# Attention tail: slot count for the softmax reciprocals, and the point at which the output-row accounting frees a row

A Trainium2 kernel in Tile, reviewed for correctness before it was run.

## The reference

~~~python
import math
import jax, jax.numpy as jnp
from jax import lax
import numpy as np
D_MODEL = 1024
BATCH = 1
SEQ = 1024
DEPTH = 1
DA_HEADS = 4
DA_QK_DIM = 64
DA_V_DIM = 2 * DA_QK_DIM
DA_QK_WIDTH = DA_HEADS * 2 * DA_QK_DIM
DA_WIDTH = DA_HEADS * DA_V_DIM
DN_HEADS = 4
DN_K_DIM = 128
DN_V_DIM = 128
DN_WIDTH = DN_HEADS * DN_V_DIM
DN_QKV_WIDTH = DN_HEADS * (2 * DN_K_DIM + DN_V_DIM)
CONV_WIDTH = 4
CHUNK = 64
MIX_WIDTH = DA_WIDTH + DN_WIDTH
D_FF = 4 * D_MODEL
Q_BLOCK = 128
EPS = 1e-6
IN_WIDTH = 2 * DA_QK_WIDTH + DA_WIDTH + DN_QKV_WIDTH + DN_WIDTH + 2 * DN_HEADS
SPLIT_1 = DA_QK_WIDTH
SPLIT_2 = SPLIT_1 + DA_QK_WIDTH
SPLIT_3 = SPLIT_2 + DA_WIDTH
SPLIT_4 = SPLIT_3 + DN_QKV_WIDTH
SPLIT_5 = SPLIT_4 + DN_WIDTH
SPLIT_6 = SPLIT_5 + DN_HEADS
kernel_name = "hymba_diffattn_gdn_sqrelu"
def rms_norm(x, w):
    xf = x.astype(jnp.float32)
    y = xf * lax.rsqrt(jnp.mean(xf * xf, axis=-1, keepdims=True) + EPS)
    return (y * w.astype(jnp.float32)).astype(x.dtype)
def l2_norm(x):
    xf = x.astype(jnp.float32)
    return xf * lax.rsqrt(jnp.sum(xf * xf, axis=-1, keepdims=True) + EPS)
def diff_attention(q, k, v, lam):
    B, S = q.shape[0], q.shape[1]
    nb = S // Q_BLOCK
    scale = DA_QK_DIM ** -0.5
    k_pos = jnp.arange(S)
    q_blocks = jnp.moveaxis(q.reshape(B, nb, Q_BLOCK, DA_HEADS, 2, DA_QK_DIM), 1, 0)
    starts = jnp.arange(nb) * Q_BLOCK
    def block(args):
        qb, start = args
        s = jnp.einsum('bqhcd,bkhcd->bhcqk', qb, k,
                       preferred_element_type=jnp.float32) * scale
        causal = (start + jnp.arange(Q_BLOCK))[:, None] >= k_pos[None, :]
        s = jnp.where(causal, s, jnp.finfo(jnp.float32).min)
        p = jax.nn.softmax(s, axis=-1)
        a = p[:, :, 0] - lam * p[:, :, 1]
        return jnp.einsum('bhqk,bkhe->bqhe', a.astype(v.dtype), v)
    out = lax.map(block, (q_blocks, starts))
    return jnp.moveaxis(out, 0, 1).reshape(B, S, DA_HEADS, DA_V_DIM)
def causal_conv_silu(x, w):
    C = x.shape[-1]
    y = lax.conv_general_dilated(
        x, w[:, None, :].astype(x.dtype), window_strides=(1,),
        padding=[(CONV_WIDTH - 1, 0)], dimension_numbers=('NWC', 'WIO', 'NWC'),
        feature_group_count=C)
    return jax.nn.silu(y)
def gated_delta_rule(q, k, v, g, beta):
    B, S, H, Dk = k.shape
    Dv = v.shape[-1]
    n = S // CHUNK
    def chunks(t):
        t = jnp.moveaxis(t.astype(jnp.float32), 2, 1)
        return t.reshape((B, H, n, CHUNK) + t.shape[3:])
    q, k, v, g, beta = (chunks(q * Dk ** -0.5), chunks(k), chunks(v), chunks(g), chunks(beta))
    g = jnp.cumsum(g, axis=-1)
    tri = jnp.tril(jnp.ones((CHUNK, CHUNK), dtype=bool))
    strict = jnp.tril(jnp.ones((CHUNK, CHUNK), dtype=bool), -1)
    gdiff = g[..., :, None] - g[..., None, :]
    decay = jnp.where(tri, jnp.exp(jnp.where(tri, gdiff, 0.0)), 0.0)
    k_beta = k * beta[..., None]
    v_beta = v * beta[..., None]
    Lmat = jnp.where(strict, jnp.einsum('bhncd,bhnjd->bhncj', k_beta, k) * decay, 0.0)
    rhs = jnp.concatenate([v_beta, k_beta * jnp.exp(g)[..., None]], axis=-1)
    sol = lax.linalg.triangular_solve(Lmat, rhs, left_side=True, lower=True, unit_diagonal=True)
    u, w = sol[..., :Dv], sol[..., Dv:]
    qk = jnp.where(tri, jnp.einsum('bhncd,bhnjd->bhncj', q, k) * decay, 0.0)
    xs = tuple(jnp.moveaxis(t, 2, 0) for t in (q, k, u, w, qk, g))
    def step(state, inp):
        q_c, k_c, u_c, w_c, qk_c, g_c = inp
        v_new = u_c - jnp.einsum('bhcd,bhde->bhce', w_c, state)
        o = (jnp.einsum('bhcd,bhde->bhce', q_c * jnp.exp(g_c)[..., None], state)
             + jnp.einsum('bhcj,bhje->bhce', qk_c, v_new))
        g_last = g_c[..., -1]
        k_dec = k_c * jnp.exp(g_last[..., None] - g_c)[..., None]
        state = state * jnp.exp(g_last)[..., None, None] + jnp.einsum('bhcd,bhce->bhde', k_dec, v_new)
        return state, o
    state0 = jnp.zeros((B, H, Dk, Dv), jnp.float32)
    _, o = lax.scan(step, state0, xs)
    o = jnp.moveaxis(o, 0, 2).reshape(B, H, S, Dv)
    return jnp.moveaxis(o, 1, 2)
def setup_inputs(seed: int = 0) -> dict:
    key = jax.random.key(seed)
    ks = jax.random.split(key, 20)
    f32 = jnp.float32
    nrm = lambda k, shape, s: jax.random.normal(k, shape, f32) * s
    dt = jnp.exp(jax.random.uniform(ks[12], (DEPTH, DN_HEADS), f32, math.log(1e-3), math.log(1e-1)))
    return {
        "x": jax.random.normal(ks[0], (BATCH, SEQ, D_MODEL), f32),
        "norm1_w": 1.0 + nrm(ks[1], (DEPTH, D_MODEL), 0.02),
        "w_in": nrm(ks[2], (DEPTH, D_MODEL, IN_WIDTH), D_MODEL ** -0.5),
        "lambda_q1": nrm(ks[3], (DEPTH, DA_QK_DIM), 0.1),
        "lambda_k1": nrm(ks[4], (DEPTH, DA_QK_DIM), 0.1),
        "lambda_q2": nrm(ks[5], (DEPTH, DA_QK_DIM), 0.1),
        "lambda_k2": nrm(ks[6], (DEPTH, DA_QK_DIM), 0.1),
        "q_norm_w": 1.0 + nrm(ks[7], (DEPTH, DA_QK_DIM), 0.02),
        "k_norm_w": 1.0 + nrm(ks[8], (DEPTH, DA_QK_DIM), 0.02),
        "da_out_norm_w": 1.0 + nrm(ks[9], (DEPTH, DA_V_DIM), 0.02),
        "conv_w": nrm(ks[10], (DEPTH, CONV_WIDTH, DN_QKV_WIDTH), CONV_WIDTH ** -0.5),
        "A_log": jnp.log(jax.random.uniform(ks[11], (DEPTH, DN_HEADS), f32, 1.0, 16.0)),
        "dt_bias": dt + jnp.log(-jnp.expm1(-dt)),
        "dn_out_norm_w": 1.0 + nrm(ks[13], (DEPTH, DN_V_DIM), 0.02),
        "w_out": nrm(ks[14], (DEPTH, MIX_WIDTH, D_MODEL), MIX_WIDTH ** -0.5),
        "norm2_w": 1.0 + nrm(ks[15], (DEPTH, D_MODEL), 0.02),
        "w_up": nrm(ks[16], (DEPTH, D_MODEL, D_FF), D_MODEL ** -0.5),
        "w_down": nrm(ks[17], (DEPTH, D_FF, D_MODEL), D_FF ** -0.5),
    }
def reference(x, norm1_w, w_in, lambda_q1, lambda_k1, lambda_q2, lambda_k2, q_norm_w, k_norm_w,
              da_out_norm_w, conv_w, A_log, dt_bias, dn_out_norm_w, w_out, norm2_w, w_up, w_down):
    B, S = x.shape[0], x.shape[1]
    for l in range(DEPTH):
        h = rms_norm(x, norm1_w[l])
        proj = h @ w_in[l]
        da_q, da_k, da_v, dn_qkv, dn_z, dn_a, dn_b = jnp.split(
            proj, [SPLIT_1, SPLIT_2, SPLIT_3, SPLIT_4, SPLIT_5, SPLIT_6], axis=-1)
        da_q = rms_norm(da_q.reshape(B, S, DA_HEADS, 2, DA_QK_DIM), q_norm_w[l])
        da_k = rms_norm(da_k.reshape(B, S, DA_HEADS, 2, DA_QK_DIM), k_norm_w[l])
        da_v = da_v.reshape(B, S, DA_HEADS, DA_V_DIM)
        lam_init = 0.8 - 0.6 * math.exp(-0.3 * l)
        lam = (jnp.exp(jnp.sum(lambda_q1[l].astype(jnp.float32) * lambda_k1[l].astype(jnp.float32)))
               - jnp.exp(jnp.sum(lambda_q2[l].astype(jnp.float32) * lambda_k2[l].astype(jnp.float32)))
               + lam_init)
        da_o = diff_attention(da_q, da_k, da_v, lam)
        da_o = rms_norm(da_o, da_out_norm_w[l]) * (1.0 - lam_init)
        dn_qkv = causal_conv_silu(dn_qkv, conv_w[l])
        dn_q, dn_k, dn_v = jnp.split(dn_qkv, [DN_HEADS * DN_K_DIM, 2 * DN_HEADS * DN_K_DIM], axis=-1)
        dn_q = l2_norm(dn_q.reshape(B, S, DN_HEADS, DN_K_DIM))
        dn_k = l2_norm(dn_k.reshape(B, S, DN_HEADS, DN_K_DIM))
        dn_v = dn_v.reshape(B, S, DN_HEADS, DN_V_DIM)
        beta = jax.nn.sigmoid(dn_b.astype(jnp.float32))
        g = -jnp.exp(A_log[l].astype(jnp.float32)) * jax.nn.softplus(
            dn_a.astype(jnp.float32) + dt_bias[l].astype(jnp.float32))
        dn_o = gated_delta_rule(dn_q, dn_k, dn_v, g, beta).astype(x.dtype)
        dn_o = rms_norm(dn_o, dn_out_norm_w[l]) * jax.nn.silu(dn_z.reshape(B, S, DN_HEADS, DN_V_DIM))
        mix = jnp.concatenate([da_o.reshape(B, S, DA_WIDTH), dn_o.reshape(B, S, DN_WIDTH)], axis=-1)
        x = x + mix @ w_out[l]
        h = rms_norm(x, norm2_w[l])
        x = x + jnp.square(jax.nn.relu(h @ w_up[l])) @ w_down[l]
    return x
_drawn_inputs = setup_inputs
def setup_inputs(seed=0):
    import zlib
    import numpy as np
    out = dict(_drawn_inputs(seed))
    spreads = {}
    factors = {'lambda_q1': 4.156,
     'lambda_k1': 3.019,
     'lambda_q2': 8.0,
     'q_norm_w': 5.334,
     'k_norm_w': 5.876,
     'da_out_norm_w': 5.063,
     'dn_out_norm_w': 7.342,
     'norm2_w': 3.504}
    for name, (base, spread) in spreads.items():
        noise = np.random.default_rng([zlib.crc32(name.encode()), seed]).standard_normal(out[name].shape)
        drawn = base * np.exp(spread * noise) if base else spread * noise
        out[name] = __import__('jax').numpy.asarray(drawn.astype(out[name].dtype))
    for name, factor in factors.items():
        out[name] = (out[name] * factor).astype(out[name].dtype)
    return out
~~~

## The kernel before

This version deadlocked:

~~~text
DeadlockException: Deadlock detected!
Tile ri_6967 (needed by I-6973, InstReciprocal from kernel.py::1134) is waiting for a slot of tag 'ri' (without tag= or offset=, a tile's tag is its name) of pool 'ap' (bufs=4); all of that tag's slots are held by ri_6728, ri_6759, ri_6882, ri_6929.
Tile mx_7074 (needed by I-7081, InstDMACopy from kernel.py::1239) is waiting for a slot of tag 'mx' (without tag= or offset=, a tile's tag is its name) of pool 'ax' (bufs=2); all of that tag's slots are held by mx_6815, mx_6956.
Tile ps_at_7023 (needed by I-7024, InstMatmult from kernel.py::1173) is waiting for a slot of tag 'px0' of pool 'px' (bufs=1); all of that tag's slots are held by ps_at_7010.
If the tiles on a line above must be live at the same time, raise bufs= for their tag or give some of them another tag.
  line 1867, in kernel: with _tile.TileContext(nc, schedule_with_timeline_sim=True) as tc:
~~~

Parts that the change does not touch are left out, as marked.

~~~python
import math
from contextlib import ExitStack
import concourse.bass as bass
import concourse.tile as tile
from concourse import mybir
from concourse.masks import make_identity
from concourse._compat import with_exitstack
F32 = mybir.dt.float32
F32R = mybir.dt.float32r
BF16 = mybir.dt.bfloat16
AF = mybir.ActivationFunctionType
ALU = mybir.AluOpType
AX = mybir.AxisListType
PSUM = bass.MemoryType.PSUM
DRAM = bass.MemoryType.DRAM
P = 128
SEQ = 1024
DM = 1024
KB = DM // P
NT = SEQ // P
HEADS = 4
DQK = 64
FF = 4096
EPS = 1e-6
LAM_INIT = 0.8 - 0.6 * math.exp(0.0)
UC = 260
SCAN_START = 18000.0
AHEAD = 2
# ... lines 29 to 32 left out
class Interleave:
    HOP = 180.0
# ... lines 35 to 133 left out
STORE = "G", 590.0, 2400.0
# ... lines 135 to 143 left out
):
    nc = tc.nc
    V, S, G, T = nc.vector, nc.scalar, nc.gpsimd, nc.tensor
# ... lines 147 to 150 left out
    const = ctx.enter_context(tc.tile_pool(name="const", bufs=1))
    dram = ctx.enter_context(tc.tile_pool(name="dram", bufs=1, space=DRAM))
    hpool = ctx.enter_context(tc.tile_pool(name="hpool", bufs=1))
    wctx = ctx.enter_context(ExitStack())
    wpool = wctx.enter_context(tc.tile_pool(name="wpool", bufs=1, side="right"))
    whpool = wctx.enter_context(tc.tile_pool(name="whpool", bufs=1, side="right"))
    FORMS = {"wraw": (wpool, [P, 2 * UC], F32, 2), "wL0": (wpool, [P, KB * UC], F32R, 1),
# ... lines 158 to 161 left out
    def laid(tag):
# ... lines 163 to 165 left out
        return pool.tile(shape, dt, tag=tag, name=tag, bufs=bufs)
# ... lines 167 to 170 left out
    for tag in ("wraw", "wL0", 0, 1, 2, "wL1", "padL", "wH0", "nss", "nr", "nrt", 3, "wH1", "padH"):
        if tag in FORMS:
            ahead[tag] = laid(tag)
        elif tag in range(4):
            smalls.append((wpool, whpool)[tag // 3].tile([P, 32], F32, name=f"small{tag}"))
        else:
            (wpool if tag == "padL" else whpool).tile([P, 8 if tag == "padL" else 80], F32, name=tag)
    zg_d = dram.tile([NT, P, 512], F32, name="zg_d")
    park_d = dram.tile([HEADS, NT, P, 5, P], F32, name="park_d")
    mixn_d = dram.tile([NT, P, 512], F32, name="mixn_d")
    mixa_d = dram.tile([NT, P, 256], F32, name="mixa_d")
    fsx_d = dram.tile([P, 1024], F32, name="fsx_d")
    fsg_d = dram.tile([P, 1024], F32, name="fsg_d")
    qk_d = dram.tile([2, 2, NT, P, 2, 2 * P], F32, name="qk_d")
    v_d = dram.tile([2, NT, P, 2, P], F32, name="v_d")
    acc_d = dram.tile([NT, P, DM], F32, name="acc_d")
    ud = {i: dram.tile([FF // 512, P, 2, 512], F32, name=f"ud{i}") for i in range(1, 8)}
    hH = hpool.tile([P, KB, SEQ], F32R, name="hH")
    hL = hpool.tile([P, KB, SEQ], F32R, name="hL")
# ... lines 190 to 216 left out
    ident = const.tile([P, P], F32, name="ident")
    make_identity(nc, ident)
    neghalf = const.tile([P, 32], F32, name="neghalf")
    V.memset(neghalf, -0.5)
    poshalf = const.tile([P, 4], F32, name="poshalf")
    V.memset(poshalf, 0.5)
    def rstd(o, ss, scale, eps, pool, tag, n):
        t = pool.tile([P, n], F32, tag=tag, name=tag) if pool else laid(tag)
# ... lines 225 to 241 left out
    pj = pctx.enter_context(tc.tile_pool(name="pj", bufs=2, space=PSUM))
    p1ctx = ctx.enter_context(ExitStack())
    ph = p1ctx.enter_context(tc.tile_pool(name="ph", bufs=2, space=PSUM, side="right"))
    pm = p1ctx.enter_context(tc.tile_pool(name="pm", bufs=2, space=PSUM, side="right"))
    pt_ = p1ctx.enter_context(tc.tile_pool(name="pt_", bufs=2, space=PSUM, side="right"))
    spctx = ExitStack()
    sp = spctx.enter_context(tc.tile_pool(name="sp", bufs=1, reuse_waits="tile"))
    gpctx = ExitStack()
    gp = gpctx.enter_context(tc.tile_pool(name="gp", bufs=1))
    n1ctx = ExitStack()
    n1 = n1ctx.enter_context(tc.tile_pool(name="n1", bufs=1, side="right"))
    ab = const.tile([P, NT, 8], F32, name="ab")
    def z_unit():
        ops = [staged(t).rearrange("p (k c) -> p k c", k=KB) for t in ("wH", "wL")]
        raws = []
        for k in range(0, KB, 2):
            raw = n1.tile([P, 2 * UC], F32, tag="wraw", name="wraw", bufs=8)
# ... lines 259 to 261 left out
    w1c = n1.tile([P, KB], F32, name="w1c")
    nc.scalar.dma_start(w1c, w1_cols)
    cuts = (slice(0, 4), slice(4, 8))
    def load_xT(tb, parts=1):
        xTs[tb] = n1.tile([P, KB, P], F32, tag="xT", name="xT", bufs=6)
# ... lines 267 to 269 left out
    def load_x(tb):
        xts[tb] = n1.tile([P, DM], F32, tag="xt", name="xt", bufs=5)
# ... lines 272 to 284 left out
    dnw4 = n1.tile([P, 4, P], F32, name="dnw4")
# ... lines 286 to 294 left out
    def z_mm(tb, u, pool=pj, tag="pj", mid=None, at=2):
        ps = pool.tile([P, 512], F32, tag=tag, name="ps_z")
# ... lines 297 to 305 left out
    def z_raw(tb, u, pool, tag, mid=None, at=2):
        ps = pool.tile([P, 512], F32, tag=tag, name="ps_z")
# ... lines 308 to 312 left out
    def z_gate(tb, u, ps, raw=False):
        n = UC if u == 0 else 252
        th = n1.tile([P, UC], F32, tag="zth", name="zth", bufs=2)
        zg = n1.tile([P, UC], F32, tag="zg", name="zg", bufs=7)
        y = ps
        if raw:
            y = n1.tile([P, UC], F32, tag="zy", name="zy", bufs=1)
# ... lines 320 to 337 left out
    def z_square(tb):
        ss = n1.tile([P, 1], F32, tag="nss", name="nss", bufs=4)
        S.activation(xts[tb], xts[tb], AF.Square, accum_out=ss)
        sums[tb] = ss
    def z_root(tb):
        r = roots[tb] = n1.tile([P, 1], F32, name=f"nr{tb}")
        rstd(r, sums[tb], 1.0 / DM, EPS, n1, "nrt", 1)
    def z_diag(tb):
        diags[tb] = n1.tile([P, P], F32, tag="dg", name="dg", bufs=4)
        S.activation(diags[tb], ident, AF.Copy, scale=roots[tb])
    def z_spread(tb):
        ps = pm.tile([P, 512], F32, tag="pm", name="ps_r")
# ... lines 350 to 367 left out
    ones = gp.tile([P, P], F32, name="ones")
    V.memset(ones, 1.0)
    tri = sp.tile([P, P], F32, name="tri")
    gt_f = gp.tile([P, P], F32, name="gt_f")
    blk = gp.tile([P, P], F32, name="blk")
    caus_f = gp.tile([P, P], F32, name="caus_f")
# ... lines 374 to 384 left out
    with tc.manual_schedule(engines={T.engine, V.engine, S.engine, G.engine}):
        pw = pm.tile([P, 512], F32, tag="pm", name="ps_w")
# ... lines 387 to 460 left out
    gt_r = gp.tile([P, P], F32R, name="gt_r")
    V.tensor_copy(gt_r, gt_f)
    identb = const.tile([P, P], BF16, name="identb")
    V.tensor_copy(identb, ident)
    caus = const.tile([P, P], BF16, name="caus")
    V.tensor_copy(caus, caus_f)
    rows = gp.tile([50, P], F32, name="rows")
# ... lines 468 to 471 left out
    pv = const.tile([P, 50], F32, name="pv")
    ps = ph.tile([P, 512], F32, tag="ph", name="ps_pv")
    T.transpose(ps[:, :50], rows, ident[:50, :50])
    V.tensor_copy(pv, ps[:, :50])
    qw = const.tile([P, 1], F32, name="qw")
    V.tensor_scalar(qw, pv[:, 48:49], DQK ** -0.5, None, ALU.mult)
    kw = pv[:, 49:50]
    lamt = gp.tile([P, 4, DQK], F32, name="lamt")
    for i, lv in enumerate((lambda_q1, lambda_k1, lambda_q2, lambda_k2)):
        nc.sync.dma_start(lamt[:, i, :], lv.partition_broadcast(P))
    lamp = gp.tile([P, 2, DQK], F32, name="lamp")
    lamv = lamt.rearrange("p (a b) d -> p a b d", b=2)
    V.tensor_tensor(lamp, lamv[:, :, 0, :], lamv[:, :, 1, :], ALU.mult)
    lams = gp.tile([P, 2], F32, name="lams")
    V.tensor_reduce(lams, lamp, axis=AX.X, op=ALU.add)
    S.activation(lams, lams, AF.Exp)
    nlam = const.tile([P, 1], F32, name="nlam")
    V.tensor_tensor(nlam, lams[:, 1:2], lams[:, 0:1], ALU.subtract)
    V.tensor_scalar(nlam, nlam, -LAM_INIT, None, ALU.add)
    dawb = const.tile([P, P], F32, name="dawb")
# ... lines 492 to 496 left out
    c32 = lambda name: sp.tile([P, 32], F32, name=name)
    beta, gg, neg_eg, eg, elast, ediff = (c32(n) for n in ("beta", "gg", "neg_eg", "eg", "elast", "ediff"))
    alog = gp.tile([P, 4], F32, name="alog")
    nc.sync.dma_start(alog, A_log.partition_broadcast(P))
    dtb = gp.tile([P, 4], F32, name="dtb")
# ... lines 502 to 507 left out
    ea = gp.tile([P, 4], F32, name="ea")
    S.activation(ea, alog, AF.Exp)
    behind.close()
    n32 = lambda name: gp.tile([P, 32], F32, name=name)
# ... lines 512 to 528 left out
    gghr = sp.tile([P, 32], F32R, name="gghr")
    gglr = sp.tile([P, 32], F32R, name="gglr")
# ... lines 531 to 533 left out
    ps = ph.tile([P, 512], F32, tag="ph", name="ps_g")
    T.matmul(ps[:, 0:32], tri, gg, start=True, stop=True)
    T.matmul(ps[:, 32:64], ones, gg, start=True, stop=True)
    cg = gp.tile([P, 64], F32, name="cg")
# ... lines 538 to 545 left out
    sf = s1ctx.enter_context(tc.tile_pool(name="sf", bufs=1, reuse_waits="tile", side="right"))
    sa = s1ctx.enter_context(tc.tile_pool(name="sa", bufs=1, reuse_waits="tile", side="right"))
    fx = sf.tile([P, 1024], F32, name="fx")
    fg = sf.tile([P, 1024], F32, name="fg")
    ft = sf.tile([P, 256], F32, name="ft")
    G.memset(fg, 0.0)
    G.memset(fg[:, ::33], 1.0)
    def ta(name, bufs, dt=F32):
        return sa.tile([P, 512], dt, tag=name, name=name, bufs=bufs)
    ssq, ssk, rq, bp, kds, vsc = smalls + [sp.tile([P, 32], F32, name=n) for n in ("kds", "vsc")]
    rvs = ssk
    cps = [sa.tile([P, 1028], F32, name=f"cp{i}") for i in range(2)]
    for cp in cps:
        V.memset(cp[:, 0:3], 0.0)
    def dn_proj(kind):
        for pr in range(2):
            with tc.issue_after(x_last.ins) if kind == 1 and pr == 0 else ExitStack():
                w = load_unit(w_units[6 + 2 * kind + pr])
            for hl in range(2):
# ... lines 565 to 567 left out
                for hf in range(2):
                    ps = pj.tile([P, 512], F32, tag="pj", name="ps_dn")
# ... lines 570 to 610 left out
    def transposed(src):
        ps = pt_.tile([P, 512], F32, tag="pt", name="ps_t")
# ... lines 613 to 615 left out
    def gram(l, r):
        ps = pm.tile([P, 512], F32, tag="pm", name="ps_m")
# ... lines 618 to 622 left out
    for h in range(HEADS):
        for hf in range(2):
# ... lines 625 to 629 left out
            pse = ph.tile([P, 512], F32, tag="ph", name="ps_e")
            T.matmul(pse, gt_r, rh, start=True, stop=False)
            T.matmul(pse, gt_r, rl, start=False, stop=True)
            dtm = sa.tile([P, 512], F32, name=f"dtm{h}{hf}")
# ... lines 634 to 650 left out
    for h, hf, y, th in skew(dn_proj(1)):
# ... lines 652 to 660 left out
        sk = sp.tile([P, 4], F32, tag="sk", name="sk", bufs=2)
        V.tensor_scalar(sk, cols4(ssk, h, hf), 4.0 * EPS, None, ALU.add)
        r2 = sp.tile([P, 4], F32, tag="r2", name="r2", bufs=2)
# ... lines 664 to 666 left out
        L = sp.tile([P, 512], F32, tag="lw", name="lt", bufs=10)
# ... lines 668 to 680 left out
    for i in range(HEADS):
        gb = sf.tile([P, 512], F32, name=f"gb{i}")
        G.memset(gb, 0.0)
        gbs.append(gb)
    W = {}
    def horner(hs, hf):
        pb, z = {}, {}
        for h in hs:
# ... lines 689 to 693 left out
            z[h] = sp.tile([P, 512], F32, tag="lw", name="W", bufs=10)
            V.transpose(z[h], gb)
        for h in hs:
            ps = ph.tile([P, 512], F32, tag="ph", name="ps_p")
# ... lines 698 to 700 left out
            pb[h] = sf.tile([P, 512], F32, tag="pb", name="pb", bufs=2)
            V.tensor_tensor(v4(pb[h])[:, :, 0:96], v4(ps)[:, :, 0:96], bc_mask(blk)[:, :, 0:96], ALU.mult)
        for m in (96, 64, 32):
            for h in hs:
                ps = ph.tile([P, 512], F32, tag="ph", name="ps_h")
# ... lines 706 to 752 left out
    pA = s2ctx.enter_context(tc.tile_pool(name="pA", bufs=1, space=PSUM, **left))
    pB = s2ctx.enter_context(tc.tile_pool(name="pB", bufs=1, space=PSUM, **left))
    sb = s2ctx.enter_context(tc.tile_pool(name="sb", bufs=1, **left))
# ... lines 756 to 758 left out
    ae = actx.enter_context(tc.tile_pool(name="ae", bufs=4, **right))
    dctx = ctx.enter_context(ExitStack())
    ap = dctx.enter_context(tc.tile_pool(name="ap", bufs=1, **right))
    sdctx = ExitStack()
    sd = sdctx.enter_context(tc.tile_pool(name="sd", bufs=1, **right))
    px = qctx.enter_context(tc.tile_pool(name="px", bufs=1, space=PSUM, **right))
    scctx = ctx.enter_context(ExitStack())
    qsc = scctx.enter_context(tc.tile_pool(name="qsc", bufs=1, space=PSUM, **right))
    flow = Interleave()
    MK = 512 + P
    mk = ap.tile([P, MK], BF16, name="mk")
    V.memset(mk[:, 0:512], 0.0)
    V.tensor_copy(mk[:, 512:MK], caus)
    def bank_tile(pool, res, name):
        return pool.tile([P, 512], F32, tag=f"{res[0]}{res[1]}", name=name)
# ... lines 774 to 777 left out
    HF = (slice(0, 64), slice(64, 128))
    TR = 110.0
# ... lines 780 to 783 left out
    def root(o, ss, scale, pool, tag, n):
        yield vec(n)
        t = pool.tile([P, n], F32, tag=tag, name=tag) if pool else laid(tag)
# ... lines 787 to 825 left out
    def scan():
        St, pks = {}, {}
        psA = pA.tile([P, 512], F32, name="ps_A")
        PA = {h: psA[:, h * P:(h + 1) * P] for h in range(HEADS)}
        def chunk_loads(c):
            pks[c] = sb.tile([P, HEADS, 3, P], F32, tag="pka", name="pka", bufs=2)
# ... lines 832 to 834 left out
        def remainder(c, pk, rr):
            for h in range(HEADS):
                i = cidx(h, c)
                yield vec(P, 60)
                rr[h] = sb.tile([P, P], F32, tag="sr", name="sr", bufs=4)
# ... lines 840 to 843 left out
        def updated(c):
            yield when(lambda: state["o1"] >= c)
            for h in range(HEADS):
                i = cidx(h, c)
                yield vec(P, 60)
                Sn = sb.tile([P, P], F32, tag=f"S{h}", name=f"S{h}", bufs=2)
# ... lines 850 to 855 left out
        for c in range(NT):
# ... lines 857 to 871 left out
            y4 = sb.tile([P, 512], F32, tag="sy", name="sy", bufs=2)
# ... lines 873 to 888 left out
    def scan_out(c, Sold, yy):
        pkb, zg = {}, {}
        def chunk_loads():
            yield when(lambda: state["o2"] >= c)
            for h in range(HEADS):
                pkb[h] = sb.tile([P, 2, P], F32, tag="pkb", name="pkb", bufs=5)
                yield load(3500.0)
                nc.sync.dma_start(pkb[h], park_d[h, c, :, 3:5, :])
        def gate_load():
            yield when(lambda: state["gates"] >= c)
            zg[0] = sb.tile([P, 512], F32, tag="zgt", name="zgt", bufs=1)
# ... lines 900 to 903 left out
        oc = sb.tile([P, 512], F32, tag="oc", name="oc", bufs=2)
        if c > 0:
            o1 = pB.tile([P, 512], F32, tag="pB", name="ps_o1")
# ... lines 907 to 919 left out
        o2 = pB.tile([P, 512], F32, tag="pB", name="ps_o2")
# ... lines 921 to 925 left out
        def finished():
# ... lines 927 to 935 left out
            so = sb.tile([P, 4], F32, tag="so", name="so", bufs=2)
            osq = sb.tile([P, P], F32, tag="osq", name="osq", bufs=1)
# ... lines 938 to 941 left out
            f = sb.tile([P, 4], F32, tag="of", name="of", bufs=2)
# ... lines 943 to 956 left out
            if c == NT - 1:
                s2ctx.close()
                spctx.close()
                mp = ctx.enter_context(tc.tile_pool(name="mp", bufs=1, **left))
# ... lines 961 to 963 left out
                pools["a2"] = bctx.enter_context(tc.tile_pool(name="a2", bufs=1, **left))
                pools["be"] = bctx.enter_context(tc.tile_pool(name="be", bufs=2, **left))
                pools["rsc"] = scctx.enter_context(tc.tile_pool(name="rsc", bufs=1, space=PSUM, **right))
                state["scan"] = True
        ends[c] = flow.task(3, finished())
    def row_tile(name):
        return pools["mp"].tile([P, DM], F32, tag="row", name=name, bufs=8)
# ... lines 971 to 977 left out
    def da_turns():
        for i in range(4 * NT):
# ... lines 980 to 987 left out
            def weighed(r=r, pt=pt, g=g, kind=kind, tb=tb):
                wv = qw if kind == 0 else kw
                yield act(256, ) if False else ("S", 370.0)
                qa = sd.tile([P, 2, 256], F32R, tag="qa", name="qa", bufs=2)
# ... lines 992 to 1000 left out
    def da_units():
        n = 0
        for i, (g, kind) in enumerate(todo_da):
            job = jobs[i]
            state["begun"] = i
            for j in range(NT):
# ... lines 1007 to 1012 left out
                ps = pj.tile([P, 512], F32, tag="pj", name="ps_qk")
# ... lines 1014 to 1021 left out
                def normed(r=r, ps=ps, g=g, kind=kind, tb=tb):
                    yield when(lambda: state["rows"] < 4)
                    state["rows"] += 1
                    if kind == 2:
                        yield act(256)
                        qn = sd.tile([P, 256], F32, tag="qn", name="qn", bufs=4)
# ... lines 1028 to 1037 left out
                    qn = sd.tile([P, 256], F32, tag="qn", name="qn", bufs=4)
                    S.copy(qn, ps[:, :256])
                    yield vec(256)
                    sn = sd.tile([P, 4], F32, tag="sn", name="sn", bufs=2)
                    V.tensor_reduce(sn, sq.rearrange("p (a d) -> p a d", d=DQK), axis=AX.X, op=ALU.add)
                    flow.leave(r)
                    rn = sd.tile([P, 4], F32, tag="rn", name="rn", bufs=2)
# ... lines 1045 to 1050 left out
                    late[-1][0].done = flow.t + flow.HOP
                t = flow.task(1, normed(), "sd")
                if i == len(todo_da) - 1:
                    over.add(tb)
                n += 1
                state["units"] = n
            if kind == 2:
                yield when(lambda: state["turned"] == 2 * NT * (g + 1)), None
                yield t, None
                state["da"] = g + 1
        yield when(lambda: not flow.open["sd"]), None
        state["begun"] = len(todo_da)
        sdctx.close()
        pctx.close()
        state["proj"] = True
    heads = {}
    def head_loads(h, pool, gate, value_gate):
        yield when(gate)
        KS = []
        hs = slice(h % 2 * P, h % 2 * P + P)
        for s in range(2):
            k = pools[pool].tile([P, SEQ], F32R, tag=f"KS{s}", name=f"KS{s}")
            yield load(6000.0)
            nc.sync.dma_start(k.bitcast(F32).rearrange("p (b t) -> p b t", t=P),
                              qk_d[h // 2, 1, :, :, s, hs].rearrange("b p t -> p b t"))
            KS.append(k)
        yield when(value_gate)
        vt = pools[pool].tile([P, NT, P], F32, tag="vt", name="vt")
        yield load(6000.0)
        nc.sync.dma_start(vt, v_d[h // 2, :, :, h % 2, :].rearrange("t p e -> p t e"))
        yield None
        heads[h] = KS, vt
    queries = {}
    def query_loads():
        for u, (h, tb) in enumerate(order):
            yield when(lambda: state["started"] > u - 2 and state["da"] > h // 2)
            qa = ap.tile([P, 2, P], F32R, tag="qa", name="qa", bufs=3)
            yield load(2300.0)
            nc.sync.dma_start(qa.bitcast(F32), qk_d[h // 2, 0, tb, :, :, h % 2 * P:h % 2 * P + P])
            queries[u] = qa, flow.t
    order = [(0, t) for t in range(NT)] + [(1, t) for t in range(NT)]
    order += [(h, t) for t in reversed(range(NT)) for h in (2, 3)]
    ready = []
    def scores():
        nsc = npe = 0
        for u, (h, tb) in enumerate(order):
            yield lambda: queries[u][1] if u in queries and h in heads else None, None
            while u < 2 * NT and u > 2 + 0.4 * (state["units"] - 3 * NT) and not state["proj"]:
                yield flow.now + 100, None
            yield when(lambda: u - state["popped"] <= (AHEAD if state["scan"] else 0)), None
            KS, vt = heads[h]
            q = queries.pop(u)[0]
            state["started"] = u + 1
            n = (tb + 1) * P
            npc = 1 if n <= 512 else 2
            pl = n // npc
            pe, ssum = [], ap.tile([P, 2], F32, tag="ssum", name="ssum", bufs=4)
            mx = ap.tile([P, 2, 2], F32, tag="mx", name="mx", bufs=4)
            for m in range(2):
                npe += 1
                ep = pools["be"] if state["scan"] and npe % 3 == 0 else ae
                pe.append(ep.tile([P, SEQ], F32, tag="pexp", name="pexp"))
            exps, entry = [], [h, tb, pe[0], None, vt, None]
            def expo(m, pe=pe, ssum=ssum, mx=mx, n=n, npc=npc):
                e = pe[m][:, :n]
                yield act(n, True)
                S.activation(e, e, AF.Exp, scale=-1.0, bias=mx[:, npc - 1, m:m + 1], accum_out=ssum[:, m:m + 1])
            def piece(pc, sc, name, expo=expo, exps=exps, pe=pe, mx=mx, npc=npc, pl=pl):
                cs = slice(pc * pl, pc * pl + pl)
                c0 = 0 if pc + 1 < npc else MK - pl
                for m in range(2):
                    yield vec(pl, 60)
                    V.tensor_tensor_reduce(pe[m][:, cs], sc[:, m, :pl], mk[:, c0:c0 + pl], -1.0,
                                           mx[:, 0, m:m + 1] if pc else 3.0e38, ALU.add, ALU.min, mx[:, pc, m:m + 1])
                    if m == 1:
                        flow.leave(name)
                    if pc + 1 == npc:
                        exps.append(flow.task(2, expo(m), "att"))
            def joined(entry=entry, exps=exps, pe=pe, ssum=ssum, n=n):
                yield lambda: max(x.done for x in exps) if len(exps) == 2 and all(x.done for x in exps) else None
                ri = ap.tile([P, 2], F32, tag="ri", name="ri", bufs=4)
                cf = ap.tile([P, 1], F32, tag="cf", name="cf", bufs=4)
                yield vec(10)
                V.reciprocal(ri, ssum)
                yield vec(1, 60)
                V.scalar_tensor_tensor(cf, ssum[:, 0:1], nlam, ri[:, 1:2], ALU.mult, ALU.mult)
                yield vec(n, 60)
                V.scalar_tensor_tensor(pe[0][:, :n], pe[1][:, :n], cf, pe[0][:, :n], ALU.mult, ALU.add)
                entry[3] = ri
            for pc in range(npc):
                nsc += 1
                if state["scan"] and nsc % 2:
                    name, sc = "rsc", pools["rsc"]
                else:
                    name, sc = "qsc", qsc
                yield 0, name
                flow.hold(name)
                sc = sc.tile([P, 2, 512], F32, tag="sc", name="ps_sc")
                cs = slice(pc * pl, pc * pl + pl)
                for i, (a, b) in enumerate(((0, 0), (1, 0), (0, 1))):
                    for m in range(2):
                        T.matmul(sc[:, m, :pl], q[HF[m], a, :], KS[b][HF[m], cs], start=i == 0, stop=i == 2)
                flow.pe(3 * fp32r(pl) + 180.0)
                flow.task(1, piece(pc, sc, name), "att")
            entry[5] = flow.task(2, joined(), "att")
            ready.append(entry)
    def values():
        outs = []
        for u in range(len(order)):
            yield lambda: ready[0][5].done if ready else None, None
            h, tb, pe, ri, vt, _t = ready[0]
            got = None
            if h >= 2 and tb not in rows_of:
                yield when(lambda: "ax" in pools and len(rows_of) + state["rows_due"] <= 1), None
                rows_of[tb] = pools["ax"].tile([P, 512], F32, tag="mx", name="mx", bufs=2)
                got = rows_got[tb] = flow.task(2, blocks(rows_of[tb][:, 0:256], mixa_d[tb]), "att")
            ats = []
            for g in range(0, tb + 1, 4):
                r = yield from flow.bank("px")
                ng = min(4, tb + 1 - g)
                pt = bank_tile(px, r, "ps_at")
                for j in range(ng):
                    T.transpose(pt[:, j * P:(j + 1) * P], pe[:, (g + j) * P:(g + j + 1) * P], ident)
                flow.pe(ng * TR)
                if g + 4 > tb:
                    ready.pop(0)
                    state["popped"] += 1
                at = ap.tile([P, 512], F32, tag="at", name="at", bufs=2)
                def copied(r=r, at=at, pt=pt, ng=ng):
                    yield act(ng * P)
                    S.copy(at[:, :ng * P], pt[:, :ng * P])
                    flow.leave(r)
                ats.append((at, flow.task(1, copied(), "att")))
            r = yield from flow.bank("px", at=ats[0][1])
            po = bank_tile(px, r, "ps_o")
            for j in range(tb + 1):
                if j == 4:
                    yield ats[1][1], None
                T.matmul(po[:, :P], ats[j // 4][0][:, (j % 4) * P:(j % 4 + 1) * P], vt[:, j, :],
                         start=(j == 0), stop=(j == tb))
                flow.pe(fp32(P))
            state["valued"] = u + 1
            def put_out(u=u, h=h, tb=tb, r=r, po=po, ri=ri):
                if u > 1:
                    yield outs[u - 2]
                yield act(P)
                if h < 2:
                    om = ap.tile([P, P], F32, tag="om", name="om", bufs=2)
                else:
                    om = rows_of[tb][:, h * P:(h + 1) * P]
                S.copy(om, po[:, :P])
                if h >= 2:
                    flow.leave(r)
                yield act(P, True)
                so = ap.tile([P, 1], F32, tag="so2", name="so2", bufs=2)
                sq = ap.tile([P, P], F32, tag="osq2", name="osq2", bufs=1)
                S.activation(sq, om, AF.Square, scale=ri[:, 0:1], accum_out=so)
                f = ap.tile([P, 1], F32, tag="of2", name="of2", bufs=2)
                yield from root(f, so, 1.0 / P, ap, "oft2", 1)
                yield vec(1)
                V.tensor_tensor(f, f, ri[:, 0:1], ALU.mult)
                yield vec(P, 60)
                if h < 2:
                    V.scalar_tensor_tensor(po[:, 2 * P:3 * P], om, f, dawb, ALU.mult, ALU.mult)
                    yield vec(P, 30)
                    V.transpose(om, po[:, 2 * P:3 * P])
                    flow.leave(r)
                    yield STORE
                    nc.gpsimd.dma_start(mixa_d[tb, :, h * P:(h + 1) * P], om)
                    yield None
                    state["mixa"] += 1
                    return
                V.scalar_tensor_tensor(om, om, f, dawb, ALU.mult, ALU.mult)
                if h == 3:
                    yield rows_got[tb]
                    state["rows_due"] += 1
                    yield None
                    loads.append((rows_of.pop(tb), tb))
            outs.append(flow.task(2, put_out(), "att"))
        state["attn"] = True
    tiles = list(reversed(range(NT)))
    landed, hns, rows_of, rows_got, loads = {}, {}, {}, {}, []
    state.update(rows_due=0, mixa=0)
    def blocks(dst, src):
        k = dst.shape[1] // P
        src = src.rearrange("(a s) (k b r) -> b s k a r", s=32, k=k, r=32)
        for b in range(4):
            yield load(2500.0)
            nc.sync.dma_start(dst[32 * b:32 * b + 32].rearrange("s (k a r) -> s k a r", k=k, r=32), src[b])
    def settle(src, tb, ks):
        sl = slice(tb * P, (tb + 1) * P)
        sv = src.rearrange("p (k t) -> p k t", t=P)
        n = P * (ks.stop - ks.start)
        yield act(n)
        S.copy(hH[:, ks, sl], sv)
        yield vec(n)
        V.tensor_tensor(hL[:, ks, sl], sv, hH[:, ks, sl].bitcast(F32), ALU.subtract)
    def mix_loads():
        yield when(lambda: state["scan"] and state["begun"] >= len(todo_da) - 1)
        for t in tiles:
            mt = pools["a2"].tile([P, 512], F32, tag="mt", name="mt", bufs=2)
            yield from blocks(mt, mixn_d[t])
            flow.task(2, mix_settle(mt, t), "att")
            yield when(lambda: len(settling) < 2)
    settling = set()
    def mix_settle(mt, t):
        settling.add(t)
        yield flow.t
        yield when(lambda: t in over)
        yield from settle(mt, t, slice(4, 8))
        settling.discard(t)
        landed[t, 4] = flow.t + flow.HOP
    def turn_last():
        for i in range(NT):
            yield when(lambda: any(x[1] in over for x in loads)), None
            x = next(x for x in loads if x[1] in over)
            r = yield from flow.bank("px")
            loads.remove(x)
            src, tb = x
            ps = bank_tile(px, r, "ps_tr")
            for j in (2, 3):
                T.transpose(ps[:, j * P:(j + 1) * P], src[:, j * P:(j + 1) * P], ident)
            flow.pe(2 * TR)
            state["rows_due"] -= 1
            def turned(r=r, src=src, tb=tb, ps=ps):
                yield from settle(ps[:, 256:512], tb, slice(2, 4))
                flow.leave(r)
                yield from settle(src[:, 0:256], tb, slice(0, 2))
                landed[tb, 0] = flow.t + flow.HOP
            flow.task(1, turned(), "att")
        yield when(lambda: state["attn"] and not flow.open["att"] and not flow.open.get("w2b0")), None
        state["closing"] = True
        scctx.close()
        dctx.close()
        bctx.close()
        pools["tp"] = tp = tpctx.enter_context(tc.tile_pool(name="tp", bufs=1, **left))
        for i in range(3):
            T_ops.append([tp.tile([P, 4, 512], F32R, tag=f"T{i}{x}", name=f"T{i}{x}") for x in "hl"])
        pools["uz"] = tpctx.enter_context(tc.tile_pool(name="uz", bufs=1, **left))
        pools["te"] = te = tctx.enter_context(tc.tile_pool(name="te", bufs=1, **left))
        pools["w2b"] = te.tile([P, DM], F32, name="w2b1")
        def again():
            yield load(4000.0)
            nc.sync.dma_start(pools["w2b"], norm2_w.partition_broadcast(P))
            yield None
            state["w2b"] = True
        flow.task(1, again())
        xz = qctx.enter_context(tc.tile_pool(name="xz", bufs=1, space=PSUM, **right))
        banks["X0"] = xz.tile([P, 2, 512], F32, name="X0")
        banks["Y"] = xz.tile([P, 2, 512], F32, name="Y")
        state["free"] = True
    state.update(closing=False, w2b=False)
    def outproj():
        yield when(lambda: state["proj"] and state["scan"]), None
        aw = dctx.enter_context(tc.tile_pool(name="aw", bufs=1, **right))
        w2b0 = aw.tile([P, DM], F32, name="w2b0")
        pools["ax"] = dctx.enter_context(tc.tile_pool(name="ax", bufs=1, **right))
        pools["pf"] = pf = pfctx.enter_context(tc.tile_pool(name="pf", bufs=1, space=PSUM, **left))
        def weights():
            yield load(4000.0)
            nc.sync.dma_start(w2b0, norm2_w.partition_broadcast(P))
        flow.task(3, weights(), "att")
        def half(job, kh, n, tb):
            sl = slice(tb * P, (tb + 1) * P)
            r = yield from flow.bank("pf", at=piece_ready(job, 0))
            wh, wl = job["w"]
            ps = bank_tile(pf, r, "ps_op")
            for k in range(4):
                kk = 4 * kh + k
                T.matmul(ps, hH[:, kk, sl], wh[:, k, :], start=(k == 0), stop=False)
                T.matmul(ps, hH[:, kk, sl], wl[:, k, :], start=False, stop=False)
                T.matmul(ps, hL[:, kk, sl], wh[:, k, :], start=False, stop=(k == 3))
                flow.pe(3 * fp32r(512))
                if k < 3:
                    yield piece_ready(job, k + 1), None
            def summed():
                a = accs[tb][:, 512 * n:512 * n + 512]
                yield vec(512)
                V.tensor_tensor(a, a, ps, ALU.add)
                flow.leave(r)
            return flow.task(1, summed(), "pf")
        def norm2(tb, pos, after):
            yield after
            yield when(lambda: pos < 4 and not state["closing"] or state["w2b"])
            w2b = pools["w2b"] if state["closing"] else w2b0
            if not state["closing"]:
                flow.open["w2b0"] = flow.open.get("w2b0", 0) + 1
            early = not state["closing"]
            yield when(lambda: pos < 4 and state["popped"] == len(order) or pos >= 4 and state["back"] > pos - 4)
            hn = ae.tile([P, SEQ], F32, tag="pexp", name="hn2")
            hn = [hn[:, 0:512], hn[:, 512:1024]]
            ss = laid("nss")
            yield load(4000.0)
            nc.sync.dma_start(acc_d[tb], accs[tb])
            for i in range(2):
                yield act(512, True)
                S.activation(hn[i], accs[tb][:, 512 * i:512 * i + 512], AF.Square, accum_out=ss[:, i:i + 1])
            yield vec(1)
            V.tensor_tensor(ss[:, 0:1], ss[:, 0:1], ss[:, 1:2], ALU.add)
            r = laid("nr")
            yield from root(r, ss[:, 0:1], 1.0 / DM, None, "nrt", 1)
            for i in range(2):
                sl = slice(512 * i, 512 * i + 512)
                if i == 0 or pos >= 4:
                    yield vec(512, 60)
                    V.scalar_tensor_tensor(hn[i], accs[tb][:, sl], r, w2b[:, sl], ALU.mult, ALU.mult)
                else:
                    yield act(512)
                    S.activation(hn[i], accs[tb][:, sl], AF.Copy, scale=r)
                    yield "G", 1250.0
# ... lines 1361 to 1399 left out
        ups["ua1"] = tpctx.enter_context(tc.tile_pool(name="ua1", bufs=1, **left))
        banks["X1"] = qctx.enter_context(tc.tile_pool(name="pl", bufs=1, space=PSUM, **left)).tile(
# ... lines 1402 to 1502 left out
    H_OPS = {1: (hH[:, k1, tok1], hL[:, k1, tok1]), 2: (hH[:, k2, tok1], hL[:, k2, tok1]),
# ... lines 1504 to 1528 left out
    def read_first():
        a0 = pools["uz"].tile([P, 2, 512], F32, tag="ua0", name="ua0")
# ... lines 1531 to 1535 left out
    def act2(t, src=None):
        S.activation(t, t if src is None else src, AF.Relu)
        S.activation(t, t, AF.Square)
    pools["ap"] = ap
    todo_da = [(g, kind) for g in range(2) for kind in (1, 0, 2)]
    for i, (g, kind) in enumerate(todo_da):
# ... lines 1542 to 1558 left out
    flow.task(1, query_loads(), "att")
    flow.task(2, head_loads(0, "ap", lambda: state["da"] > 0, lambda: True), "att")
    flow.task(3, head_loads(1, "a2", lambda: state["scan"] and state["started"] >= NT - 3, lambda: True), "att")
    flow.task(2, head_loads(2, "ap", lambda: state["da"] > 1 and state["started"] >= NT, lambda: state["valued"] >= NT),
              "att")
    flow.task(2, head_loads(3, "a2", lambda: state["da"] > 1 and state["started"] >= 2 * NT,
# ... lines 1565 to 1573 left out
    octx.enter_context(tc.tile_pool(name="pad", bufs=1, **right)).tile([P, 40], F32, name="pad")
    op_ = octx.enter_context(tc.tile_pool(name="op", bufs=1, **right))
    uctx = ctx.enter_context(ExitStack())
    for name, cx, tags in (("ur0", tpctx, []), ("up1", uctx, ["b", "s4"]), ("up0", uctx, ["ud", "c", "s3"])):
        pool = cx.enter_context(tc.tile_pool(name=name, bufs=1, **left))
        ups.update((tag, pool) for tag in tags)
        if not tags:
            ur0 = pool.tile([P, 4, 512], F32, name="ur0")
    ups["ua0"] = pools["uz"]
    X = [banks["X0"], banks["X1"]]
    Y, Z = banks["Y"], banks["Z"]
    H_OPS.update({6: T_ops[0], 7: T_ops[1], 4: T_ops[2]})
    NG = FF // 512
    CH = {1: "a", 2: "b", 5: "c", 6: "c", 3: "b", 7: "c", 4: "d"}
    WS = {5: ("c", "c", "d", ALU.add), 6: ("c", "c", "a", ALU.subtract), 3: ("b", "b", "c", ALU.subtract),
# ... lines 1589 to 1599 left out
    def operand(src):
        o = [op_.tile([P, 4, 256], F32R, tag="op", name="op", bufs=5) for _ in range(2)]
        split(o, src)
        return o
    def u_tile(g, n):
        tag = f"ua{g % 2}" if n == "a" else "ud" if n == "d" else n
        u[g][n] = ups[tag].tile([P, 2, 512], F32, tag=tag, name=tag, bufs=2 if n == "d" else 1)
# ... lines 1607 to 1618 left out
    def rounded(g, i):
        early[g, i] = [op_.tile([P, 4, 256], F32R, tag="op", name="op", bufs=5) for _ in range(2)]
# ... lines 1621 to 1726 left out
    ur = ctx.enter_context(tc.tile_pool(name="ur", bufs=1, **right))
# ... lines 1728 to 1731 left out
    NK = FF // 2048
# ... lines 1733 to 1736 left out
    urs = [ur0] + [ur.tile([P, 4, 512], F32, name=f"ur{i}") for i in (1, 2)]
    wds = [{} for _ in range(NK)]
    W_AT = dict(a=(0, lo), b=(0, hi), d=(1, hi), c=(1, lo))
    halves = [(kg, i, s) for kg in range(NK) for i in (1, 5, 6, 3, 7, 2, 4) for s in range(2)]
    def dn_raw(kg, n, s):
        h, cs = W_AT[n]
        if n == "c":
            t = pools["uc"].tile([P, 4, 512], F32, tag=f"c{s}", name="dw")
        else:
            t = pools["tp"].tile([P, 4, 512], F32, tag=f"T{'abd'.index(n)}{'hl'[s]}", name="dw")
# ... lines 1747 to 1804 left out
    pools["uc"] = tpctx.enter_context(tc.tile_pool(name="uc", bufs=1, **left))
    urs.append(pools["uc"].tile([P, 4, 512], F32, name="ur3"))
# ... lines 1807 to 1837 left out
_INS = ['x', 'x_cols', 'w1_cols', 'w_z', 'w_units', 'lambda_q1', 'lambda_k1', 'lambda_q2', 'lambda_k2', 'q_norm_w', 'k_norm_w',
        'da_out_norm_w', 'conv_w', 'A_log', 'dt_bias', 'dn_out_norm_w', 'w_halves', 'norm2_w', 'w_up', 'w_down']
_OUTS = [((1, 1024, 1024), 'float32')]
# ... lines 1841 to 1850 left out
def kernel(**inputs):
# ... lines 1852 to 1859 left out
    for name in _INS:
        a = _np.ascontiguousarray(inputs[name])
        arrays[f"in_{name}_dram"] = a
        args.append(nc.dram_tensor(f"in_{name}_dram", a.shape, _mybir.dt.from_np(a.dtype), kind="ExternalInput").ap())
    for i, (shape, dtype) in enumerate(_OUTS):
        dt = _mybir.dt.from_np(_np.dtype(dtype))
        args.append(nc.dram_tensor(f"out_{i}_dram", shape, dt, kind="ExternalOutput").ap())
# ... lines 1867 to 1872 left out
~~~

## The change

The change removes a slot deadlock in the interleaved attention and output-projection phase. It deepens the `ri` ring from four to six, so that reciprocals of units still being scored can coexist with those whose outputs are still being normalised. It also moves the `rows_due` decrement to the end of `turned`, so that a third `mx` row is requested only once every reader of an older row has been issued.

~~~diff
--- before.py
+++ after.py
@@ -1127,9 +1127,9 @@
                     if pc + 1 == npc:
                         exps.append(flow.task(2, expo(m), "att"))
             def joined(entry=entry, exps=exps, pe=pe, ssum=ssum, n=n):
                 yield lambda: max(x.done for x in exps) if len(exps) == 2 and all(x.done for x in exps) else None
-                ri = ap.tile([P, 2], F32, tag="ri", name="ri", bufs=4)
+                ri = ap.tile([P, 2], F32, tag="ri", name="ri", bufs=6)
                 cf = ap.tile([P, 1], F32, tag="cf", name="cf", bufs=4)
                 yield vec(10)
                 V.reciprocal(ri, ssum)
                 yield vec(1, 60)
@@ -1270,14 +1270,14 @@
             ps = bank_tile(px, r, "ps_tr")
             for j in (2, 3):
                 T.transpose(ps[:, j * P:(j + 1) * P], src[:, j * P:(j + 1) * P], ident)
             flow.pe(2 * TR)
-            state["rows_due"] -= 1
             def turned(r=r, src=src, tb=tb, ps=ps):
                 yield from settle(ps[:, 256:512], tb, slice(2, 4))
                 flow.leave(r)
                 yield from settle(src[:, 0:256], tb, slice(0, 2))
                 landed[tb, 0] = flow.t + flow.HOP
+                state["rows_due"] -= 1
             flow.task(1, turned(), "att")
         yield when(lambda: state["attn"] and not flow.open["att"] and not flow.open.get("w2b0")), None
         state["closing"] = True
         scctx.close()
~~~

## The check

The check is the build for the chip, then a run in the instruction-level simulator with its race detector on. The run must end, and the outputs must be finite and agree with the reference within bounds. The ways it can end:

A. it passes
B. a data race: two accesses to the same memory (SBUF, PSUM or DRAM) that nothing orders, a PSUM bank conflict among them
C. a semaphore race: a wait that different increments can meet, or an increment or clear that is not ordered with a wait and can change what the wait sees
D. deadlock or hang: instructions wait on each other for ever, whether the build finds the cycle, the simulator stops, or the run times out
E. NaN or inf turns up in an output or on the way
F. wrong values: finite, but they differ from the reference by more than the check allows
G. a read of memory that was never written or still holds another tile's data, or an access out of bounds
H. the build refuses the kernel: no space, an operand or instruction that the hardware rules do not allow, or a check of the builder such as low-precision accumulation
I. the chip stops the program with an error

## The review, before the run

**Reported deadlock.** Assume V keeps its issue order, as the manual schedule suggests. V stops at `V.reciprocal(ri, ssum)` for a fifth `ri`, because the oldest holder's last reader, `V.tensor_tensor(f, f, ri[:, 0:1], ALU.mult)`, comes later on V. The `px0` wait then looks like a consequence: the ACT copy that frees `ps_at_7010` sits behind work that needs V.

**Rows (`ax`/`mx`, two slots).**
- Writers are the `blocks` DMA (columns 0:256) and `S.copy(om, po[:, :P])` with the V scaling (columns 256:512).
- Readers are the two transposes in `turn_last` and then the second `settle` call.
- Previously `rows_due` fell right after the transposes. A third row could be issued before the ACT and DVE reads of `src[:, 0:256]`.
- Now the decrement follows the last `settle`, whose final V instruction is issued in the same step. With `len(rows_of) + state["rows_due"] <= 1`, at most one unfinished row exists when a new one is made, so two slots suffice.
- The brief double count between `rows_due += 1` and `rows_of.pop(tb)` only delays.

**Can the later decrement stall the interleaver?** `values` holds no bank while it waits for a row. `turned` needs one `px` bank, ACT and DVE, none of which depends on `values` advancing. `ax` opens only after `proj`, so every tile is already in `over`. `turned` stays in group "att", so the closing wait covers it. `state` is a mutated dict, so no rebinding problem arises. No cycle found.

**`ri`, six slots: the place of least trust.**
- `scores(w)` needs `popped >= w-2`, so w-2, w-1 and w may be unpopped.
- Unit w-3 has just been popped. With two `px` banks, w-4 may still hold its `po` bank, while w-5 and w-6 must have issued `S.copy(om, ...)`.
- Structurally that is w-6 to w, seven live tiles against six slots.
- Seven requires `put_out(w-6)` to remain between its copy and `f*ri` through two units of value work and all of `scores`, `piece`, `expo` and `joined` for w.
- The failed build had exactly five live at that point, since all older tiles had been released.
- The row gate now also holds `values` at an h=2 unit e until the row containing e-3 has settled, which lets older outputs drain.
- The odd chain waits on `rows_got` after its `ri` is dead, so slow loads do not extend `ri` lifetimes directly.
- Six therefore looks sufficient in the modelled timing, though no line of code proves it.

**Other rings.**
- `ssum` and `cf` end inside `joined`, and the `ap` `mx` tile ends in `expo`, before it. Popping w-3 requires its `joined` to be done, so three live against four slots.
- `pexp`: six consecutive tiles split 4/2 between `ae` and `be`, matching the slots once `scan` is true. `hn2` waits for `popped == len(order)`.
- `so2` and `of2`: `yield outs[u - 2]` keeps two in flight against two slots.
- `at`: the next unit's copies follow the previous `po` matmuls.

**Data order.** `turn_last` reads both head columns after h=3 finishes. There is no explicit wait for h=2, but the even chain starts earlier and has no load wait, so overtaking is improbable.

A second doubt predates the change. The first row load reads `mixa_d[7]`, while unit 15 stores its head-1 half in `put_out`. No visible line uses `state["mixa"]` as a gate. An ungated load issued before that store would read unwritten DRAM. The use may lie in omitted lines.

**PSUM.** `ps_tr` leaves its bank only after both readers of columns 256:512 are issued. Bank use is unchanged, and the count fits the eight banks the Trainium skill's PSUM page gives.

**Space and numerics.** Two more [P, 2] fp32 slots add 16 bytes per partition before padding. The layout is tight, so a refusal is possible but small. No arithmetic, shape or dtype changes.

Chances: A 56%, B 3%, C 1%, D 21%, E 4%, F 4%, G 5%, H 5%, I 1%.

Forecast: A

## The result

The version produced NaN or inf.

~~~text
NonfiniteError: mixa_d_86 has 4096 nan elements, 50%
~~~

## The repair

A later version passed the same check. Against the failing version:

~~~diff
--- before.py
+++ after.py
@@ -1155,19 +1155,20 @@
             entry[5] = flow.task(2, joined(), "att")
             ready.append(entry)
     def values():
         outs = []
         for u in range(len(order)):
             yield lambda: ready[0][5].done if ready else None, None
             h, tb, pe, ri, vt, _t = ready[0]
             got = None
             if h >= 2 and tb not in rows_of:
-                yield when(lambda: "ax" in pools and len(rows_of) + state["rows_due"] <= 1), None
+                yield when(lambda: "ax" in pools and len(rows_of) + state["rows_due"] <= 1
+                           and stored.get(tb) == 2), None
                 rows_of[tb] = pools["ax"].tile([P, 512], F32, tag="mx", name="mx", bufs=2)
                 got = rows_got[tb] = flow.task(2, blocks(rows_of[tb][:, 0:256], mixa_d[tb]), "att")
             ats = []
             for g in range(0, tb + 1, 4):
                 r = yield from flow.bank("px")
                 ng = min(4, tb + 1 - g)
                 pt = bank_tile(px, r, "ps_at")
                 for j in range(ng):
                     T.transpose(pt[:, j * P:(j + 1) * P], pe[:, (g + j) * P:(g + j + 1) * P], ident)
@@ -1212,31 +1213,32 @@
                 yield vec(P, 60)
                 if h < 2:
                     V.scalar_tensor_tensor(po[:, 2 * P:3 * P], om, f, dawb, ALU.mult, ALU.mult)
                     yield vec(P, 30)
                     V.transpose(om, po[:, 2 * P:3 * P])
                     flow.leave(r)
                     yield STORE
                     nc.gpsimd.dma_start(mixa_d[tb, :, h * P:(h + 1) * P], om)
                     yield None
-                    state["mixa"] += 1
+                    stored[tb] = stored.get(tb, 0) + 1
                     return
                 V.scalar_tensor_tensor(om, om, f, dawb, ALU.mult, ALU.mult)
                 if h == 3:
                     yield rows_got[tb]
                     state["rows_due"] += 1
                     yield None
                     loads.append((rows_of.pop(tb), tb))
             outs.append(flow.task(2, put_out(), "att"))
         state["attn"] = True
     tiles = list(reversed(range(NT)))
     landed, hns, rows_of, rows_got, loads = {}, {}, {}, {}, []
-    state.update(rows_due=0, mixa=0)
+    stored = {}
+    state.update(rows_due=0)
     def blocks(dst, src):
         k = dst.shape[1] // P
         src = src.rearrange("(a s) (k b r) -> b s k a r", s=32, k=k, r=32)
         for b in range(4):
             yield load(2500.0)
             nc.sync.dma_start(dst[32 * b:32 * b + 32].rearrange("s (k a r) -> s k a r", k=k, r=32), src[b])
     def settle(src, tb, ks):
         sl = slice(tb * P, (tb + 1) * P)
         sv = src.rearrange("p (k t) -> p k t", t=P)
~~~

## Which parts matter

Each of these was run through the same check:

- the repair without its part at lines 1164 to 1164 (from `yield when(lambda: "ax" in pools and len(rows_of) + state["rows_due"] `) of the failing version: produced NaN or inf, as before

## Why

**The fault.** A row is requested with this gate:

`yield when(lambda: "ax" in pools and len(rows_of) + state["rows_due"] <= 1), None`

The load follows at once: `blocks(rows_of[tb][:, 0:256], mixa_d[tb])`. The gate checks that the destination pool is open and that a slot can be had. It says nothing about the source, `mixa_d[tb]`.

**Who writes the source.** Columns 0:128 and 128:256 of `mixa_d[tb]` are stored by `put_out` for heads 0 and 1. From `order`, unit 7 is (0, 7), unit 15 is (1, 7) and unit 16 is (2, 7). The first row request is therefore for `tb` 7, one unit after the unit that produces its head-1 half.

`values` spawns `put_out` for unit 15 as a separate task and moves on. That task still has to:
- wait for `outs[u - 2]`;
- copy, square, take the root, scale and transpose;
- reach `STORE` and `nc.gpsimd.dma_start(mixa_d[tb, :, h * P:(h + 1) * P], om)`.

For unit 16, `values` waits only for that unit's `joined`, which may have finished ahead of time because `scores` runs ahead, and for the gate. Nothing makes the load come after the store.

**Why nothing repaired it.** Dependences are recorded in the order in which instructions are issued. A load issued before the store gets no read-after-write edge. It is instead an earlier reader that the store must follow. So the load reads bytes that were never written, and the simulator fills such bytes with NaN.

**The arithmetic.** `blocks` splits a [128, 256] source as `"(a s) (k b r) -> b s k a r"` with `s=32`, `r=32` and `k` = 2. One DMA reads `src[b]`, which is 32 × 2 × 4 × 32 = 8192 elements. Half of that is 4096, which is one value of `k`, that is, one head's share of that DMA: 128 rows × 32 columns. This matches `mixa_d_86 has 4096 nan elements, 50%`, as it would be if one head had been stored and the other had not.

**The repair.** The added term `and stored.get(tb) == 2` holds the request until the stores of both heads of that tile have been issued. `stored[tb] = stored.get(tb, 0) + 1` runs after the store has been issued and its `yield None` has resumed. The store then comes first, and the load receives a true dependence on it. This cures the order and does not merely quiet the check. Without the gate line the run gives NaN as before, so that line decides.

`stored = {}` and the per-tile increment only feed the gate. Removing `state["mixa"]` is tidying: the repaired version deletes its initial value as well and still passes, so the passing version does not need it.

The wait adds no cycle in the code shown. `values` holds no `px` bank there, and `put_out` for unit 15 does not need `values` to advance.

**Relation to the change.** The `ri` count appears in no printed condition on this load, and the later `rows_due` decrement does not touch this order for the first row, since `rows_of` is empty and `rows_due` is 0 at that point. The ungated load was already in the version that deadlocked. That version stopped in the build, so the load was never simulated.

**Not settled.** The message names neither the tile index nor the head; `tb` 7 and head 1 are the likeliest reading of the code order. No run separates the `ri` part from the `rows_due` part in curing the deadlock.

## On a chip

Yes. With the load issued before the store, the program itself puts the read first, so on a chip part or all of the attention output for one head of those rows would be whatever the scratch buffer held: wrong and possibly finite values with no error. This rests on the code; the Trainium skill's page "DMA: Bandwidth & Descriptors" adds that a DMA reading what an earlier DMA wrote must wait for the earlier one's completion semaphore, and nothing on the printed path of the failing version made this load wait for that head's store.

## The review in hindsight

The review named the cause and chose another letter. It wrote: "The first row load reads `mixa_d[7]`, while unit 15 stores its head-1 half in `put_out`. No visible line uses `state["mixa"]` as a gate." It then let the point go with "The use may lie in omitted lines", gave E 4% and G 5%, and forecast A.

The step that went wrong was giving the doubt so little weight when most of the path was printed. From the gate in `values`, through `flow.task(2, blocks(...), "att")`, to `nc.sync.dma_start` in `blocks`, no condition names the store. The printed wait before `ax` opens in `outproj` is for `proj` and `scan`. A reader of `state["mixa"]` in omitted lines could have held this load only through something that path waits on, such as the start of `outproj`.

The remark that the doubt "predates the change" also carried no reassurance: the earlier version deadlocked in the build, so its data order had never been simulated. Working out the lengths would have helped as well. `put_out` has a long chain of steps before `STORE`, while the load can be issued as soon as the gate opens.

The conclusion on slots held as far as it was tested: this version got through the build, so six `ri` slots were enough in this schedule.

## What to carry to other kernels

When a generator or task scheduler decides issue order, check for every load from a DRAM scratch buffer whose stores it issues too that its gate waits for the stores of that same region; a gate that only tests for a free destination slot leaves such a source unprotected. Automatic dependence tracking follows issue order, so a load issued too early becomes an ordered read of unwritten memory. A counter that is incremented but tested on no path to the load orders nothing. A version that stopped at a build-time deadlock has proved nothing about its data order.
